# A change to a kernel

A Trainium2 kernel in raw Bass. Each change is traced through the code before it is run; then its result is given, and at the end why.

## The inputs

From the reference program:

~~~python
D_MODEL = 1024
BATCH = 1
SEQ = 1024
DEPTH = 2
CHUNK = 64
N_META = 16
N_HEADS_A = 8
HEAD_DIM = 64
D_A = N_HEADS_A * HEAD_DIM
N_IDX_HEADS = 8
IDX_DIM = HEAD_DIM
TOPK_MAX = 256
POOL_WINDOWS = (2, 4, 8, 16)
N_POOL_GROUPS = len(POOL_WINDOWS)
D_B = D_MODEL // 2
POOL_GROUP_DIM = D_B // N_POOL_GROUPS
Q_BLOCK = 128
ROPE_THETA = 10000.0
EPS = 1e-6
NEG_INF = -1e30
IN_WIDTHS = (D_A, HEAD_DIM, HEAD_DIM, D_A, D_B, D_B, N_IDX_HEADS * IDX_DIM, IDX_DIM, N_IDX_HEADS, 2 * D_MODEL)
D_IN = sum(IN_WIDTHS)
DEPTH_2 = 1
GRID_W = 64
NA_HEADS = 8
NA_KH_MAX = 8
NA_KW = 16
NA_WIDTH = NA_HEADS * HEAD_DIM
SWA_Q_HEADS = 8
SWA_KV_HEADS = 2
SWA_WINDOW = 128
SWA_BLOCK = 128
SWA_Q_WIDTH = SWA_Q_HEADS * HEAD_DIM
SWA_KV_WIDTH = SWA_KV_HEADS * HEAD_DIM
ROPE_THETA_2 = 500000.0
ROPE_DIM = HEAD_DIM // 4
D_FF = 4 * D_MODEL
IN_WIDTH = 3 * NA_WIDTH + SWA_Q_WIDTH + 2 * SWA_KV_WIDTH + 2 * D_MODEL
DEEPNORM_ALPHA = (2.0 * DEPTH_2) ** 0.25
LN_EPS = 1e-5
MASK_VALUE = -1e30
def setup_inputs(seed=0):
    out = dict(first_inputs(seed))
    for name, value in second_inputs(seed + 1).items():
        if name != "x":
            out[name + "_2"] = value
    return out
def setup_inputs(seed=0):
    import zlib
    import numpy as np
    out = dict(_drawn_inputs(seed))
    spreads = {}
    factors = {'meta_tokens': 3.588,
     'q_norm_gain': 8.0,
     'k_norm_gain': 8.0,
     'pool_b': 6.192,
     'ln0_b_2': 2.797,
     'b_in_2': 8.0,
     'na_rpb_2': 8.0,
     'swa_sink_2': 8.0,
     'w_branch_na_2': 3.879,
     'w_branch_swa_2': 4.924,
     'w_out_2': 3.046,
     'b_out_2': 3.352,
     'ln1_b_2': 2.782,
     'b_ff1_2': 7.003,
     'b_ff2_2': 3.33,
     'ln2_b_2': 2.794}
    for name, (base, spread) in spreads.items():
        noise = np.random.default_rng([zlib.crc32(name.encode()), seed]).standard_normal(out[name].shape)
        drawn = base * np.exp(spread * noise) if base else spread * noise
        out[name] = jnp.asarray(drawn.astype(out[name].dtype))
    for name, factor in factors.items():
        out[name] = (out[name] * factor).astype(out[name].dtype)
    return out
~~~

## The kernel

This version passes the check below. Parts that the changes do not touch are left out, as marked.

~~~python
from contextlib import ExitStack
import numpy as np
import concourse.bass as bass
from concourse import mybir
F32 = mybir.dt.float32
F32R = mybir.dt.float32r
ALU = mybir.AluOpType
ACT = mybir.ActivationFunctionType
P = 128
D = 1024
KC = D // P
SEQ = 1024
META = 16
T = SEQ + META
TP = 1044
PIECE1 = TP // 3
DEPTH = 2
HEADS, HD = 8, 64
CHUNK, TOPK = 64, 256
NQ = SEQ // P
WINDOWS = (2, 4, 8, 16)
EPS, LN_EPS = 1e-6, 1e-5
# ... lines 23 to 28 left out
BANK = 512
SCALE = HD ** -0.5
IDX_SCALE = (HEADS ** -0.5) * (HD ** -0.5)
Q0, K0, GA0, U0, GB0, QI0, KI0, MG0 = 0, 512, 640, 1152, 1664, 2176, 2688, 2760
# ... lines 33 to 40 left out
SCORE_COLS = _at
class Signals:
# ... lines 43 to 50 left out
    def inc(self, name, *key, by=1):
        s = self.sem(name)
        self.count[name] += by
        assert (name, *key) not in self.seen, (name, key)
        self.seen[(name, *key)] = self.count[name]
        return s, by
    def dma(self, name, *key):
        return self.inc(name, *key, by=16)
    def at(self, name, *key):
        if self.known is not None:
            return self.sem(name), self.known[(name, *key)]
        return self.sem(name), 1
def program(nc, a, known):
    ctx = ExitStack()
    with ctx:
        S = Signals(ctx, nc, known)
        def sb(name, shape, dt=F32, into=ctx):
            return into.enter_context(nc.sbuf_tensor(name, shape, dt))
        ident = sb("ident", [P, P])
# ... lines 70 to 74 left out
        qk_gain = sb("qk_gain", [P, DEPTH, 2])
# ... lines 76 to 95 left out
        tm = sb("tm", [P, 4, TP])
        H = sb("H", [P, 2, KC, TP], F32R)
        X = sb("X", [P, KC, TP])
        QS = sb("QS", [P, KC, TP], F32R)
        KK = sb("KK", [P, 2, TP], F32R)
        V = sb("V", [P, 9, HD])
        SC = sb("SC", [P, SCORE_COLS])
        def over(first, names):
            out, at = [], first
            for name, shape, dt in names:
                at = -(-at // 32) * 32
                out.append(nc.alloc_sbuf_tensor_at(name, shape, dt, offset=at))
                at += 4 * int(np.prod(shape[1:]))
            return out
        x_at, chunk = nc.sbuf_base - 4 * (2 * KC * TP + 2 * TP + 9 * HD + SCORE_COLS), 4 * TP
# ... lines 111 to 116 stand in the diff
        Q2, K2, V2, bias_e, bias_i, colmask, rowmask, swmask, trig2 = over(z_at, [
            ("Q2", [P, 2, SEQ], F32R), ("K2", [P, 2, 2, SEQ], F32R), ("V2", [P, NQ, P], F32),
            ("bias_e", [P, 2, 14, GRID], F32), ("bias_i", [P, 2, 9, GRID], F32), ("colmask", [P, 14, GRID], F32),
# ... lines 120 to 123 left out
        big = [ctx.enter_context(nc.psum_tensor(f"big{i}", [P, 3 * BANK], F32)) for i in range(2)]
        small = [ctx.enter_context(nc.psum_tensor(f"small{i}", [P, BANK], F32)) for i in range(2)]
# ... lines 126 to 130 left out
        sg_d = dram("silu_scratch", [4, P, TP])
# ... lines 132 to 135 left out
        def ps3(s, rows=slice(0, P)):
            return big[s][rows, :].rearrange("p (b n) -> p b n", b=3)[:, :, 0:PIECE1]
        def v3(ap):
            return ap.rearrange("p (b n) -> p b n", b=3)
        def ps2(s, rows=slice(0, P)):
            return big[s][rows, 0:SEQ]
        pieces1 = [(i * BANK, i * PIECE1, PIECE1) for i in range(3)]
        pieces2 = [(i * BANK, i * BANK, BANK) for i in range(2)]
        loads = []
        def wsrc(w, l, col, n, rows):
            return w[l][:, col:col + n].rearrange("(k p) n -> p k n", p=P), n, rows
        for l in range(DEPTH):
# ... lines 148 to 160 stand in the diff
                loads.append((("yb", l, m), *wsrc(a["w_branch_b"], l, m * P, P, 4)))
            for m in range(8):
                loads.append((("ma", l, m), *wsrc(a["w_in"], l, MG0 + m * P, P, 8)))
# ... lines 164 to 244 left out
        score_units = [(c, hh, j) for c in range(4) for hh in range(2) for j in range(1, NQ)]
# ... lines 246 to 259 left out
                out += [(k[0], 1, k[1]) for k in kts if k[1] < P]
            return out
        def square_sums(key, cols):
# ... lines 263 to 268 stand in the diff
        def _(sp):
            consts = [(ident[:], a["c_ident"]), (rot1[:], a["c_rot1"]), (rot2[:], a["c_rot2"]),
                      (headmean[:], a["c_headmean"]), (allmean[:], a["c_allmean"]),
# ... lines 272 to 288 left out
            for i, (dst, src) in enumerate(consts):
                sp.dma_start(dst, src, allow_slow_non_contiguous=True).then_inc(*S.dma("constants", i))
# ... lines 291 to 300 left out
        def _(pe):
            free = {0: None, 1: None}
            turn = [0]
            def claim(key, emptied_by):
                s = psum_of[key] = turn[0] % 2
                turn[0] += 1
                if free[s] is not None:
                    for e in free[s]:
                        pe.wait_ge(*S.at(*e))
                free[s] = emptied_by
                return s
            def project(job, rhs, pieces, emptied_by, parts=None):
                n = nload[job]
                _, _, cols, rows = loads[n]
                s = claim(job, emptied_by)
                pe.wait_ge(*S.at("weight_lo", n))
                w = [wsp[:, n % 2, part, :].rearrange("p (k n) -> p k n", k=KC) for part in range(2)]
                mm = None
                for k in range(rows):
                    if parts is not None:
                        pe.wait_ge(*S.at(*parts(k)))
                    for i, (wp, xp) in enumerate(((0, 0), (0, 1), (1, 0))):
                        for o, t0, width in pieces:
                            mm = pe.matmul(big[s][0:cols, o:o + width], w[wp][:, k, 0:cols],
                                           rhs(xp, k)[:, t0:t0 + width],
                                           start=(k == 0 and i == 0), stop=(k == rows - 1 and i == 2))
                mm.then_inc(*S.inc("projected", job))
            def plain(name, key, lhsT, rhs_list, pieces, emptied_by, waits, rows=P):
                s = claim((name, *key), emptied_by)
                mm = None
# ... lines 331 to 338 left out
            def attention(units):
                def scores(u):
                    if u["i"] >= 1 and u is not units[0]:
                        pe.wait_ge(*S.at("masked", u["i"] - 1))
                    mm = None
                    for part in range(2):
                        for o, w, k in u["k"][part]:
                            mm = pe.matmul(big[0][:, o:o + w], u["q"], k, start=(part == 0), stop=(part == 1))
                    mm.then_inc(*S.inc("logits", u["i"]))
                def transposes(u, prev):
# ... lines 349 to 352 left out
                    for kt, rows, _ in u["kts"]:
                        mm = pe.transpose(big[1][:, kt * P:(kt + 1) * P], Pb[:, u["i"] % 2, kt * P:(kt + 1) * P],
                                          ident[:])
                    mm.then_inc(*S.inc("turned", u["i"]))
                def values(u, index):
# ... lines 358 to 363 left out
                    for i, (kt, rows, v) in enumerate(u["kts"]):
                        mm = pe.matmul(small[u["hh"]][:, 0:HD], PT[0:rows, u["i"] % 2, kt, :], v,
# ... lines 366 to 389 left out
            for j in range(NQ + 1):
# ... lines 391 to 393 left out
                for c in range(KC):
                    mm = pe.transpose(big[s][:, c * P:c * P + rows], tm[0:rows, j % 2, c * P:(c + 1) * P],
                                      ident[0:rows, 0:rows])
                mm.then_inc(*S.inc("x_transposed", j))
            hi_lo = lambda buf: (lambda part, k: buf[:, part, k, :])
            halves = lambda buf: (lambda part, k: buf[:, 4 * part + k, :])
            for l in range(DEPTH):
                plain("mean_square", (l,), allmean[:], square_sums(("rms", l), slice(0, TP)), pieces1,
                      [("variance", "rms", l)], [("square_sum", "rms", l, 6), ("square_sum_odd", "rms", l, 7)])
                def head_norm_and_rotate(key, y, rows, sq):
                    if sq is not None:
                        plain("head_square", key, headmean[0:rows, 0:rows], [sq], pieces1,
# ... lines 406 to 412 stand in the diff
                                (lambda k: ("normed_lo", "rms", l, k)) if c == 0 else None)
# ... lines 414 to 419 stand in the diff
                pe.wait_ge(*S.at("w_copied", l))
                for j in range(1, NQ):
# ... lines 422 to 431 stand in the diff
                        for j in range(1, NQ):
                            n = visible(j)
                            s = claim(("index", l, c, hh, j), [("relued", l, c, hh, j)])
                            for part in range(2):
                                for o in range(0, n, BANK):
                                    w = min(BANK, n - o)
                                    mm = pe.matmul(big[s][:, o:o + w],
# ... lines 439 to 461 stand in the diff
                            (lambda k: ("pool_lo", l, k)) if m == 0 else None)
                for m in range(8):
                    project(("ma", l, m), hi_lo(H), pieces1, [("ma_sigmoid", l, m)])
                pe.wait_ge(*S.at("q_stacked", "q", l, 3))
                pe.wait_ge(*S.at("k_split", "k", l))
                pe.wait_ge(*S.at("v_ready", l))
# ... lines 468 to 483 left out
            def turn_values(what, c):
                s = claim(("v", what, c), [("v_ready", what, c)])
                pe.wait_ge(*S.at("v_biased", what, c))
                for kt in range(NQ):
                    mm = pe.transpose(big[s][:, kt * P:(kt + 1) * P], tm[:, (c + 1) % 2, kt * P:(kt + 1) * P], ident[:])
# ... lines 489 to 533 left out
            for t in range(NQ):
                s = claim(("final", t), [("out_copied", t)])
                pe.wait_ge(*S.at("ln_normed", 2, KC - 1))
                for c in range(KC):
# ... lines 538 to 544 stand in the diff
                if n >= 2:
                    act.wait_ge(*S.at("projected", loads[n - 2][0]))
                act.wait_ge(*S.at(f"weights{n % RAW}", n))
# ... lines 548 to 550 left out
        def act_attention(act, units, per_chunk, chunk_done):
            for k in range(len(units) + 4):
                if k < len(units):
# ... lines 554 to 559 left out
                    act.activation(Pb[:, i % 2, 0:u["n"]], Lb[:, i % 2, 0:u["n"]], ACT.Exp, bias=negmax[:, i % 4:i % 4 + 1],
                                   scale=SCALE, accum_out=rowsum[:, i % 4:i % 4 + 1]).then_inc(*S.inc("exped", i))
# ... lines 562 to 581 left out
        def _(act):
            weight_hi(act, 0)
            weight_hi(act, 1)
            def after(job):
                weight_hi(act, nload[job] + 2)
# ... lines 587 to 593 stand in the diff
                    act.activation(pool_bs[:, l, i:i + 1], pool_b[:, l, i:i + 1], ACT.Copy,
                                   scale=pool_s[:, l, i:i + 1]).then_inc(*S.inc("pool_bias", l, i))
            act.activation(sink[:, 1, :], sink[:, 0, :], ACT.Copy, scale=1.0 / SCALE).then_inc(*S.inc("sink8"))
            for j in range(NQ + 1):
                act.wait_ge(*S.at("x_transposed", j))
                t0, rows = (0, META) if j == 0 else (META + (j - 1) * P, P)
                act.activation(X[:, :, t0:t0 + rows],
                               big[j % 2][:, 0:KC * P].rearrange("p (k n) -> p k n", k=KC)[:, :, 0:rows],
                               ACT.Copy).then_inc(*S.inc("x_turned", j))
            def split_hi(name, key, dst, src, waits):
                for w in waits:
                    act.wait_ge(*S.at(*w))
                act.activation(dst, src, ACT.Copy).then_inc(*S.inc(name, *key))
            def square(key, c, x, cols, waits):
# ... lines 608 to 612 left out
                act.activation(dst, x, ACT.Square).then_inc(*S.inc("squared", *key, c))
            for l in range(DEPTH):
                for c in range(KC):
                    if l == 0:
                        waits = [("x_turned", NQ), ("x_padded",)]
                    else:
                        act.wait_ge(*S.at("residual", l - 1, c))
                        after(("out", l - 1, c))
                        waits = [("mix_lo", l - 1, 4 + c)] if 2 <= c < 4 else []
                    square(("rms", l), c, X[:, c, :], slice(0, TP), waits)
# ... lines 623 to 629 stand in the diff
                        part = slice(hh * HD, (hh + 1) * HD)
                        act.activation(dst[part, k + hh, :], src[part], ACT.Copy)\
                            .then_inc(*S.inc("q_hi", name, *key, hh))
                def split_k(name, key, src, dst_lo, dst_hi):
                    act.wait_ge(*S.at("roped", name, *key))
                    for half, dst in enumerate((dst_lo, dst_hi)):
                        act.activation(dst, src, ACT.Copy).then_inc(*S.inc("k_hi", name, *key, half))
                for c in range(5):
                    if c < 4:
                        s, x, y = psum_of[("q", l, c)], sc4[2 * (c % 2)], sc4[2 * (c % 2) + 1]
                        act.wait_ge(*S.at("projected", ("q", l, c)))
                        if c >= 2:
                            act.wait_ge(*S.at("q_stacked", "q", l, c - 2))
                        act.activation(v3(x), ps3(s), ACT.Square).then_inc(*S.inc("head_squared", "q", l, c))
                        act.activation(v3(y), ps3(s), ACT.Copy, scale=qk_gain[:, l, 0:1])\
                            .then_inc(*S.inc("raw_copied", "q", l, c))
# ... lines 646 to 649 left out
                s, lo64 = psum_of[("ki", l)], slice(0, HD)
                act.wait_ge(*S.at("projected", ("ki", l)))
                act.activation(v3(tm[lo64, 3, :]), ps3(s, lo64), ACT.Copy).then_inc(*S.inc("raw_copied", "ki", l))
# ... lines 653 to 723 stand in the diff
                    act.activation(v3(tm[:, m % 2, :]), ps3(psum_of[("mb", l, m)]), ACT.Sigmoid)\
                        .then_inc(*S.inc("mb_sigmoid", l, m))
                    after(("mb", l, m))
                    act.wait_ge(*S.at("projected", ("yb", l, m)))
# ... lines 728 to 732 left out
                for m in range(8):
                    act.wait_ge(*S.at("projected", ("ma", l, m)))
# ... lines 735 to 738 left out
                    act.dma_start(ga_d[m], tm[:, m % 2, :]).then_inc(*S.dma(f"ma_out{m % 2}", l, m))
# ... lines 740 to 748 left out
            def ln(i, c0, waits):
# ... lines 750 to 860 left out
        def _(pool):
            def lo_part(ins, name, *key):
                ins.then_inc(*S.inc(name, *key))
            def subtract(name, key, dst, src, hi, waits):
                for w in waits:
                    pool.wait_ge(*S.at(*w))
                pool.tensor_tensor(dst, src, hi.bitcast(F32), ALU.subtract).then_inc(*S.inc(name, *key))
            def weight_lo(n):
                if n < len(loads):
                    _, _, cols, rows = loads[n]
# ... lines 871 to 873 left out
            def after(job):
                weight_lo(nload[job] + 2)
# ... lines 876 to 896 left out
            def times_cos(key, dst, src, trig, waits):
                for w in waits:
                    pool.wait_ge(*S.at(*w))
                pool.tensor_tensor(dst, src, trig, ALU.mult).then_inc(*S.inc("times_cos", *key))
            def add_square(key, cols, c):
# ... lines 902 to 904 left out
                pool.tensor_tensor(total, total, tm[:, 1, cols], ALU.add).then_inc(*S.inc("square_sum_odd", *key, c))
            lo64 = slice(0, HD)
            for l in range(DEPTH):
                for c in range(3, KC if l == 0 else 0, 2):
                    add_square(("rms", l), slice(0, TP), c)
                for c in range(KC):
                    subtract("normed_lo", ("rms", l, c), H[:, 1, c, :], tm[:, 1 + c % 2, :], H[:, 0, c, :],
                             [("normed_hi", "rms", l, c)])
                x_read = [("normed", "rms", l, KC - 1), ("x_saved", l - 1, 7) if l else ("x_stored",)]
# ... lines 914 to 920 stand in the diff
                    if c >= 1:
                        x, y = sc4[2 * ((c - 1) % 2)], sc4[2 * ((c - 1) % 2) + 1]
                        times_cos(("q", l, c - 1), x, y, trig1[:, 0, :],
                                  [("raw_copied", "q", l, c - 1), ("head_square", "q", l, c - 1)])
# ... lines 925 to 939 stand in the diff
                    src, d, slot = tm[:, 0, :], 1, 1
                    while d < w:
                        dst = tm[:, slot, :]
                        pool.tensor_copy(dst[:, 0:d], src[:, 0:d]).then_inc(*S.inc("window_edge", l, g, d))
                        pool.tensor_tensor(dst[:, d:TP], src[:, d:TP], src[:, 0:TP - d], ALU.add)\
# ... lines 945 to 947 left out
                        src, d, slot = dst, 2 * d, 3 - slot
                    pool.tensor_tensor(src[:, 0:16], src[:, 0:16], edge[:, g, :], ALU.mult)\
                        .then_inc(*S.inc("window_count", l, g))
                    pool.wait_ge(*S.at("window_count", l, g))
                    pool.tensor_scalar(src, src, 1.0 / w, None, ALU.mult).then_inc(*S.inc("window_mean", l, g))
# ... lines 953 to 964 stand in the diff
                    after(("yb", l, m))
                    pool.wait_ge(*S.at("mb_sigmoid", l, m))
                    pool.wait_ge(*S.at("yb_copied", l, m))
                    y = tm[:, 2 + m % 2, :]
                    pool.tensor_tensor(y, y, tm[:, m % 2, :], ALU.mult).then_inc(*S.inc("yb_gated", l, m))
# ... lines 970 to 1009 left out
            def ln(i, c0):
# ... lines 1011 to 1086 left out
        def _(dve):
            steps = [0]
            def step(ins):
                steps[0] += 1
                ins.then_inc(*S.inc("vector_step", steps[0]))
                dve.wait_ge(*S.at("vector_step", steps[0]))
            def wait(*events):
# ... lines 1094 to 1100 stand in the diff
                wait(("rooted", *key))
                step(dve.reciprocal(out, rt))
                step(dve.tensor_tensor(rt, va, out, ALU.mult))
                step(dve.scalar_tensor_tensor(rt, rt, -0.5, out, ALU.mult, ALU.mult))
                dve.scalar_tensor_tensor(out, rt, 1.5, out, ALU.add, ALU.mult).then_inc(*S.inc("rstd", *key))
                wait(("rstd", *key))
            def rotate(key, x, y, src, sin, last=None):
                wait(("rotated", *key), ("times_cos", *key))
                dve.tensor_tensor(y, src, sin, ALU.mult).then_inc(*S.inc("rot_times_sin", *key))
                wait(("rot_times_sin", *key))
            def stack_q(name, key, src, dst):
                for hh in range(2):
                    own, other = slice(hh * HD, (hh + 1) * HD), slice((1 - hh) * HD, (2 - hh) * HD)
                    wait(("q_hi", name, *key, hh))
                    dve.tensor_tensor(dst(hh, other), src[own], dst(hh, own).bitcast(F32), ALU.subtract)\
                        .then_inc(*(S.inc("q_stacked", name, *key) if hh else S.inc("q_stacking", name, *key)))
            def split_k(name, l, src):
                wait(("k_hi", name, l, 1))
                for half in range(2):
                    dve.tensor_tensor(KK[half * HD:(half + 1) * HD, 1, :], src, KK[0:HD, 0, :].bitcast(F32), ALU.subtract)\
                        .then_inc(*(S.inc("k_split", name, l) if half else S.inc("k_splitting", name, l)))
            def attention(units, mask_waits, gate):
                for k in range(len(units) + 3):
                    if k < len(units):
# ... lines 1125 to 1129 left out
                        dve.tensor_tensor_reduce(out=Lb[:, i % 2, 0:u["n"]], in0=big[0][:, 0:u["n"]], in1=u["mask"],
                                                 scale=1.0, scalar=start, op0=ALU.add, op1=ALU.max,
# ... lines 1132 to 1139 left out
                    if 2 <= k <= len(units) + 1:
                        u, i = units[k - 2], units[k - 2]["i"]
                        s, slot = rowsum[:, i % 4:i % 4 + 1], (k - 2) // 2 % 2
# ... lines 1143 to 1149 left out
                        dve.tensor_scalar(Ob[:, slot, u["hh"] * HD:(u["hh"] + 1) * HD],
                                          small[u["hh"]][:, 0:HD],
                                          rowinv[:, i % 4:i % 4 + 1], None, ALU.mult).then_inc(*S.inc("normed_out", i))
            def add_square(key, cols, c):
                total = square_sums(key, cols)[0]
                wait(("squared", *key, c), ("square_sum", *key, c - 2) if c > 2 else ("squared", *key, 0))
                dve.tensor_tensor(total, total, tm[:, 0, cols], ALU.add).then_inc(*S.inc("square_sum", *key, c))
            def sum_x(i, c, x, event):
                if c >= 1:
                    total = square_sums(("ln", i), slice(0, SEQ))[0]
                    wait(event(c), ("x_sum", i, c - 1) if c > 1 else event(0))
                    dve.tensor_tensor(total, total if c > 1 else x(0), x(c), ALU.add).then_inc(*S.inc("x_sum", i, c))
            X0 = lambda c: X[:, c, META:META + SEQ]
            X2 = lambda c: X[:, c, 0:SEQ]
            dve.memset(X[:, :, T:TP], 0.0).then_inc(*S.inc("x_padded"))
            lo64 = slice(0, HD)
            for l in range(DEPTH):
# ... lines 1167 to 1169 left out
                rstd(("rms", l), ("mean_square", l), ps3(psum_of[("mean_square", l)]), EPS)
                for c in range(KC):
                    if c >= 2:
# ... lines 1173 to 1179 stand in the diff
                    rstd(("head", "q", l, c), ("head_square", "q", l, c), ps3(psum_of[("head_square", "q", l, c)]), EPS)
                    rotate(("q", l, c), x, v3(y), ps3(psum_of[("rotated", "q", l, c)]), v3(trig1[:, 1, :]))
                    step(dve.tensor_tensor(x, x, y, ALU.add))
                    dve.tensor_tensor(x, x, tm[:, 2, :], ALU.mult).then_inc(*S.inc("roped", "q", l, c))
                    stack_q("q", (l, c), x, lambda hh, rows: QS[rows, 2 * c + hh, :])
                rotate(("ki", l), None, v3(tm[lo64, 3, :]), ps3(psum_of[("rotated", "ki", l)], lo64), v3(trig1[lo64, 1, :]))
# ... lines 1186 to 1192 stand in the diff
                    dve.tensor_tensor(tm[:, 2, :], tm[:, 2, :], tm[:, 3, :], ALU.add)\
                        .then_inc(*S.inc("roped", "qi", l, c))
                    stack_q("qi", (l, c), tm[:, 2, :], lambda hh, rows: QIPB[rows, 2 * (c % 2) + hh, :])
                    for hh in range(2):
                        for j in range(1, NQ):
# ... lines 1198 to 1201 left out
                            if h == 0:
                                ins = dve.tensor_scalar(sc, r, w, None, ALU.mult)
                            else:
                                wait(("score_added", l, *score_units[nrelu - (NQ - 1)]))
# ... lines 1206 to 1211 stand in the diff
                    dve.memset(hidden[j], NEG).then_inc(*S.inc("hidden_keys", l, j))
                rounds = [(r, j) for r in range(TOPK // 8) for j in range(1, NQ)]
                for x in range(len(rounds) + 1):
# ... lines 1215 to 1218 left out
                            .then_inc(*S.inc("eight", l, r, j))
                    if x >= 1:
                        r, j = rounds[x - 1]
# ... lines 1222 to 1236 stand in the diff
                    dve.tensor_scalar(sc, sc, TAKEN / 2, NEG, ALU.is_gt, ALU.mult).then_inc(*S.inc("mask_made", l, j))
                for j in range(1, NQ):
                    wait(("mask_made", l, j))
                    dve.memset(hidden[j], NEG).then_inc(*S.inc("mask_ready", l, j))
                def gate(u, bank):
                    c, slot = u["c"], tm[:, 2 + u["c"] % 2, :]
                    if u["q0"] == 0:
                        wait((f"silu_in{c % 2}", l, c), ("attn_lo", l, c - 2) if c >= 2 else ("ma_out1", l, 7))
                        dve.memset(slot[:, T:TP], 0.0).then_inc(*S.inc("attn_padded", l, c))
                    wait(("out_turned", u["i"]))
                    cols = slice(u["q0"], u["q0"] + u["nq"])
# ... lines 1248 to 1250 left out
                for m in range(8):
                    t = tm[:, m % 2, :]
                    wait(("projected", ("ya", l, m)), (f"mix_in{m % 2}", "b", l, m))
# ... lines 1254 to 1256 left out
                    dve.tensor_tensor(t, t, tm[:, 2 + m % 2, :], ALU.add).then_inc(*S.inc("mixed", l, m))
# ... lines 1258 to 1265 left out
            def ln(i, c0):
                cols = slice(c0, c0 + SEQ)
# ... lines 1268 to 1408 left out
~~~

## The check

Each version is built for the chip and then run in the instruction-level simulator with its race detector on. The run must end, and the outputs must be finite and agree with the reference within bounds. A version can fail by a data race, a semaphore race, a deadlock, NaN or inf, wrong values, a read of memory that it has not written, or a refusal by the build. The simulator fills memory that was never written with NaN and refuses most reads of bytes that still belong to an earlier tile.

## Change 1, to the kernel above

~~~diff
--- before.py
+++ after.py
@@ -111,6 +111,7 @@
         z_at = x_at + KC * chunk
         QIPB, = over(x_at, [("QIPB", [P, KC, TP], F32R)])
         trig1, pw = over(x_at + 5 * chunk, [("trig1", [P, 2, TP], F32), ("pw", [P, 4, P], F32)])
+        k_roped, = over(x_at + 4 * chunk, [("k_roped", [P, TP], F32)])
         Lb, Pb, PT, Ob, mask0 = over(x_at, [("Lb", [P, 2, 1040], F32), ("Pb", [P, 2, 9 * P], F32),
                                             ("PT", [P, 2, 9, P], F32), ("Ob", [P, 2, P], F32),
                                             ("mask0", [P, visible(0)], F32)])
@@ -148,13 +149,14 @@
             for c in range(4):
                 loads.append((("q", l, c), *wsrc(a["w_in"], l, Q0 + c * P, P, 8)))
             loads.append((("ki", l), *wsrc(a["w_in"], l, KI0, 72, 8)))
+            loads.append((("kv", l), *wsrc(a["w_in"], l, K0, P, 8)))
             for c in range(4):
                 loads.append((("qi", l, c), *wsrc(a["w_in"], l, QI0 + c * P, P, 8)))
-            loads.append((("kv", l), *wsrc(a["w_in"], l, K0, P, 8)))
+            loads.append((("gatea", l, 0), *wsrc(a["w_in"], l, GA0, P, 8)))
             for g in range(4):
                 loads.append((("u", l, g), *wsrc(a["w_in"], l, U0 + g * P, P, 8)))
                 loads.append((("gateb", l, g), *wsrc(a["w_in"], l, GB0 + g * P, P, 8)))
-            for c in range(4):
+            for c in range(1, 4):
                 loads.append((("gatea", l, c), *wsrc(a["w_in"], l, GA0 + c * P, P, 8)))
             for m in range(8):
                 loads.append((("mb", l, m), *wsrc(a["w_in"], l, MG0 + D + m * P, P, 8)))
@@ -263,6 +265,7 @@
             if key == ("ln", 2):
                 return [tm[:, 2, cols], tm[:, 3, cols]]
             return [norm_sums[:, i, cols] for i in range(2)]
+        sc4 = [SC[:, i * TP:(i + 1) * TP] for i in range(4)]
         psum_of = {}
         block = ctx.enter_context(nc.Block())
         @block.sync
@@ -406,7 +409,6 @@
                               [("variance", "head", *key)], [("head_squared", *key)], rows)
                     plain("rotated", key, rot1[0:rows, 0:rows], [y], pieces1, [("rot_times_sin", *key)],
                           [("raw_copied", *key)], rows)
-                sc4 = [SC[:, i * TP:(i + 1) * TP] for i in range(4)]
                 for c in range(5):
                     if c < 4:
                         project(("q", l, c), hi_lo(H), pieces1, [("raw_copied", "q", l, c)],
@@ -414,6 +416,7 @@
                     if c >= 1:
                         head_norm_and_rotate(("q", l, c - 1), sc4[2 * ((c - 1) % 2) + 1], P, sc4[2 * ((c - 1) % 2)])
                 project(("ki", l), hi_lo(H), pieces1, [("w_copied", l)])
+                project(("kv", l), hi_lo(H), pieces1, [("v_copied", l)])
                 plain("rotated", ("ki", l), rot1[0:HD, 0:HD], [tm[0:HD, 3, :]], pieces1,
                       [("rot_times_sin", "ki", l)], [("raw_copied", "ki", l)], HD)
                 s = claim(("w", l), [("w_ready", l)])
@@ -422,10 +425,22 @@
                     mm = pe.transpose(big[s][:, j * 8:(j + 1) * 8], tm[HD:HD + 8, 3, META + j * P:META + (j + 1) * P],
                                       ident[HD:HD + 8, HD:HD + 8])
                 mm.then_inc(*S.inc("w_turned", l))
+                project(("qi", l, 0), hi_lo(H), pieces1, [("raw_copied", "qi", l, 0)])
+                head_norm_and_rotate(("k", l), sc4[1][0:HD], HD, sc4[0][0:HD])
+                s = claim(("v", l), [("v_ready", l)])
+                pe.wait_ge(*S.at("v_copied", l))
+                for kt in range(9):
+                    rows = min(P, T - kt * P)
+                    mm = pe.transpose(big[s][0:rows, kt * HD:(kt + 1) * HD], sc4[1][HD:P, kt * P:kt * P + rows],
+                                      ident[HD:P, HD:P])
+                mm.then_inc(*S.inc("v_turned", l))
                 for c in range(4):
-                    project(("qi", l, c), hi_lo(H), pieces1, [("raw_copied", "qi", l, c)])
                     plain("rotated", ("qi", l, c), rot1[:], [tm[:, 3, :]], pieces1,
                           [("rot_times_sin", "qi", l, c)], [("raw_copied", "qi", l, c)])
+                    if c < 3:
+                        project(("qi", l, c + 1), hi_lo(H), pieces1, [("raw_copied", "qi", l, c + 1)])
+                    else:
+                        project(("gatea", l, 0), hi_lo(H), pieces1, [("gatea_silu", l, 0)])
                     pe.wait_ge(*S.at("q_stacked", "qi", l, c))
                     pe.wait_ge(*S.at("k_split", "ki", l))
                     for hh in range(2):
@@ -439,23 +454,19 @@
                                                    QIPB[:, 2 * (c % 2) + hh, META + j * P:META + (j + 1) * P],
                                                    KK[:, part, o:o + w], start=(part == 0), stop=(part == 1))
                             mm.then_inc(*S.inc("index_scores", l, c, hh, j))
-                project(("kv", l), hi_lo(H), pieces1, [("v_copied", l)])
-                head_norm_and_rotate(("k", l), tm[0:HD, 3, :], HD, tm[0:HD, 0, :])
-                s = claim(("v", l), [("v_ready", l)])
-                pe.wait_ge(*S.at("v_copied", l))
-                for kt in range(9):
-                    rows = min(P, T - kt * P)
-                    mm = pe.transpose(big[s][0:rows, kt * HD:(kt + 1) * HD], tm[HD:P, 3, kt * P:kt * P + rows],
-                                      ident[HD:P, HD:P])
-                mm.then_inc(*S.inc("v_turned", l))
-                for g in range(4):
-                    project(("u", l, g), hi_lo(H), pieces1, [("u_copied", l, g)])
-                    project(("gateb", l, g), hi_lo(H), pieces1, [("gateb_silu", l, g)])
+                def pool_mix(g):
                     pe.wait_ge(*S.at("pool_weights", l))
                     plain("pool_mixed", (l, g), pw[:, g, :], [tm[:, 0, :]], pieces1, [("pool_scaled", l, g)],
                           [("pooled", l, g)])
-                for c in range(4):
+                for g in range(4):
+                    project(("u", l, g), hi_lo(H), pieces1, [("u_copied", l, g)])
+                    if g:
+                        pool_mix(g - 1)
+                    project(("gateb", l, g), hi_lo(H), pieces1, [("gateb_silu", l, g)])
+                for c in range(1, 4):
                     project(("gatea", l, c), hi_lo(H), pieces1, [("gatea_silu", l, c)])
+                    if c == 1:
+                        pool_mix(3)
                 for m in range(8):
                     project(("mb", l, m), hi_lo(H), pieces1, [("mb_sigmoid", l, m)])
                     project(("yb", l, m), halves(QIPB), pieces1, [("yb_copied", l, m)],
@@ -538,7 +549,11 @@
                     mm = pe.transpose(big[s][:, c * P:(c + 1) * P], X[:, c, t * P:(t + 1) * P], ident[:])
                 mm.then_inc(*S.inc("final_turned", t))
         def chain_temps(key):
-            return (2, 3, 0) if key[0] in ("rms", "ln") else (0, 1, 2) if key[1] == "q" else (1, 2, 0)
+            if key[0] in ("rms", "ln"):
+                return [tm[:, i, :] for i in (2, 3, 0)]
+            if key[1] == "q":
+                return [tm[:, i, :] for i in (0, 1, 2)]
+            return [tm[:, 0, :], tm[:, 1, :], sc4[2]]
         def weight_hi(act, n):
             if n < len(loads):
                 job, _, cols, rows = loads[n]
@@ -587,7 +602,7 @@
             def root(key, rows=slice(0, P), cols=TP):
                 sq, rt, _ = chain_temps(key)
                 act.wait_ge(*S.at("variance", *key))
-                act.activation(tm[rows, rt, 0:cols], tm[rows, sq, 0:cols], ACT.Sqrt).then_inc(*S.inc("rooted", *key))
+                act.activation(rt[rows, 0:cols], sq[rows, 0:cols], ACT.Sqrt).then_inc(*S.inc("rooted", *key))
             act.wait_ge(*S.at("constants_here"))
             for l in range(DEPTH):
                 for i in range(4):
@@ -623,7 +638,6 @@
                 root(("rms", l))
                 for c in range(KC):
                     split_hi("normed_hi", ("rms", l, c), H[:, 0, c, :], tm[:, 1 + c % 2, :], [("normed", "rms", l, c)])
-                sc4 = [SC[:, i * TP:(i + 1) * TP] for i in range(4)]
                 def split_q(name, key, src, dst, k, rows=2):
                     act.wait_ge(*S.at("roped", name, *key))
                     for hh in range(2):
@@ -653,71 +667,86 @@
                 act.activation(v3(tm[HD:HD + 8, 3, :]), ps3(s, slice(HD, HD + 8)), ACT.Copy)\
                     .then_inc(*S.inc("w_copied", l))
                 after(("ki", l))
+                s = psum_of[("kv", l)]
+                act.wait_ge(*S.at("projected", ("kv", l)))
+                act.wait_ge(*S.at("q_stacked", "q", l, 2))
+                act.activation(v3(sc4[0][lo64]), ps3(s, lo64), ACT.Square).then_inc(*S.inc("head_squared", "k", l))
+                act.activation(v3(sc4[1][lo64]), ps3(s, lo64), ACT.Copy, scale=qk_gain[lo64, l, 1:2])\
+                    .then_inc(*S.inc("raw_copied", "k", l))
+                act.activation(v3(sc4[1][HD:P]), ps3(s, slice(HD, P)), ACT.Copy).then_inc(*S.inc("v_copied", l))
+                after(("kv", l))
                 split_k("ki", (l,), tm[lo64, 2, :], KK[0:HD, 0, :], KK[HD:P, 0, :])
                 act.wait_ge(*S.at("w_turned", l))
                 act.activation(widx[:, 1:NQ, :],
                                big[psum_of[("w", l)]][:, 8:NQ * 8].rearrange("p (j h) -> p j h", h=8), ACT.Copy,
                                scale=IDX_SCALE).then_inc(*S.inc("w_ready", l))
-                nrelu = 0
-                for c in range(4):
+                def take_qi(c):
                     act.wait_ge(*S.at("projected", ("qi", l, c)))
                     act.wait_ge(*S.at("q_stacked", "qi", l, c - 1) if c else S.at("k_split", "ki", l))
                     act.activation(v3(tm[:, 3, :]), ps3(psum_of[("qi", l, c)]), ACT.Copy)\
                         .then_inc(*S.inc("raw_copied", "qi", l, c))
                     after(("qi", l, c))
+                def gate_a(c, slot, wait):
+                    act.wait_ge(*S.at("projected", ("gatea", l, c)))
+                    act.wait_ge(*S.at(*wait))
+                    act.activation(v3(tm[:, slot, :]), ps3(psum_of[("gatea", l, c)]), ACT.Silu)\
+                        .then_inc(*S.inc("gatea_silu", l, c))
+                    act.wait_ge(*S.at("gatea_silu", l, c))
+                    act.dma_start(sg_d[c], tm[:, slot, :]).then_inc(*S.dma(f"gate_out{c % 2}", "a", l, c))
+                    after(("gatea", l, c))
+                take_qi(0)
+                root(("head", "k", l), lo64)
+                s = psum_of[("v", l)]
+                act.wait_ge(*S.at("v_turned", l))
+                act.activation(V[:, 0:8, :], big[s][:, 0:8 * HD].rearrange("p (k d) -> p k d", k=8), ACT.Copy)\
+                    .then_inc(*S.inc("v_part", l))
+                act.activation(V[0:META, 8, :], big[s][0:META, 8 * HD:9 * HD], ACT.Copy).then_inc(*S.inc("v_ready", l))
+                nrelu = 0
+                for c in range(4):
                     if c == 0:
                         act.wait_ge(*(S.at("x_saved", l - 1, 7) if l else S.at("x_stored")))
                     split_q("qi", (l, c), tm[:, 2, :], QIPB, 2 * (c % 2))
+                    if c < 3:
+                        take_qi(c + 1)
+                    else:
+                        gate_a(0, 3, ("roped", "qi", l, 3))
                     for hh in range(2):
                         for j in range(1, NQ):
                             n = visible(j)
                             act.wait_ge(*S.at("index_scores", l, c, hh, j))
                             if nrelu >= 2:
                                 act.wait_ge(*S.at("score_added", l, *score_units[nrelu - 2]))
+                            elif nrelu == 0:
+                                act.wait_ge(*S.at("roped", "k", l))
                             act.activation(tm[:, nrelu % 2, 0:n], big[psum_of[("index", l, c, hh, j)]][:, 0:n], ACT.Relu)\
                                 .then_inc(*S.inc("relued", l, c, hh, j))
                             nrelu += 1
-                s = psum_of[("kv", l)]
-                act.wait_ge(*S.at("projected", ("kv", l)))
-                act.wait_ge(*S.at("score_added", l, *score_units[-1]))
-                act.wait_ge(*S.at("q_stacked", "qi", l, 3))
-                act.activation(v3(tm[lo64, 0, :]), ps3(s, lo64), ACT.Square).then_inc(*S.inc("head_squared", "k", l))
-                act.activation(v3(tm[lo64, 3, :]), ps3(s, lo64), ACT.Copy, scale=qk_gain[lo64, l, 1:2])\
-                    .then_inc(*S.inc("raw_copied", "k", l))
-                act.activation(v3(tm[HD:P, 3, :]), ps3(s, slice(HD, P)), ACT.Copy).then_inc(*S.inc("v_copied", l))
-                after(("kv", l))
-                root(("head", "k", l), lo64)
-                split_k("k", (l,), tm[lo64, 1, :], KK[0:HD, 0, :], KK[HD:P, 0, :])
-                s = psum_of[("v", l)]
-                act.wait_ge(*S.at("v_turned", l))
-                act.activation(V[:, 0:8, :], big[s][:, 0:8 * HD].rearrange("p (k d) -> p k d", k=8), ACT.Copy)\
-                    .then_inc(*S.inc("v_part", l))
-                act.activation(V[0:META, 8, :], big[s][0:META, 8 * HD:9 * HD], ACT.Copy).then_inc(*S.inc("v_ready", l))
-                for g in range(4):
-                    act.wait_ge(*S.at("projected", ("u", l, g)))
-                    act.wait_ge(*S.at("k_split", "k", l) if g == 0 else S.at("pool_mixed", l, g - 1))
-                    act.activation(v3(tm[:, 0, :]), ps3(psum_of[("u", l, g)]), ACT.Copy).then_inc(*S.inc("u_copied", l, g))
-                    after(("u", l, g))
-                    act.wait_ge(*S.at("projected", ("gateb", l, g)))
-                    if g:
-                        act.wait_ge(*S.at("pool_gated", l, g - 1))
-                    act.activation(v3(tm[:, 3, :]), ps3(psum_of[("gateb", l, g)]), ACT.Silu)\
-                        .then_inc(*S.inc("gateb_silu", l, g))
-                    after(("gateb", l, g))
+                act.wait_ge(*S.at("index_scores", l, 3, 1, NQ - 1))
+                split_k("k", (l,), k_roped[lo64, :], KK[0:HD, 0, :], KK[HD:P, 0, :])
+                def pool_scale(g):
                     act.wait_ge(*S.at("pool_mixed", l, g))
                     act.wait_ge(*S.at("pool_bias", l, g))
                     act.activation(v3(tm[:, 1, :]), ps3(psum_of[("pool_mixed", l, g)]), ACT.Identity,
                                    scale=pool_s[:, l, g:g + 1], bias=pool_bs[:, l, g:g + 1])\
                         .then_inc(*S.inc("pool_scaled", l, g))
                     split_hi("pool_hi", (l, g), QIPB[:, g, :], tm[:, 1, :], [("pool_gated", l, g)])
-                for c in range(4):
-                    act.wait_ge(*S.at("projected", ("gatea", l, c)))
-                    act.wait_ge(*S.at("pool_lo", l, 3) if c < 2 else S.at(f"gate_out{c % 2}", "a", l, c - 2))
-                    act.activation(v3(tm[:, c % 2, :]), ps3(psum_of[("gatea", l, c)]), ACT.Silu)\
-                        .then_inc(*S.inc("gatea_silu", l, c))
-                    act.wait_ge(*S.at("gatea_silu", l, c))
-                    act.dma_start(sg_d[c], tm[:, c % 2, :]).then_inc(*S.dma(f"gate_out{c % 2}", "a", l, c))
-                    after(("gatea", l, c))
+                for g in range(4):
+                    act.wait_ge(*S.at("projected", ("u", l, g)))
+                    act.wait_ge(*S.at("score_added", l, *score_units[-1]) if g == 0 else S.at("pool_mixed", l, g - 1))
+                    act.activation(v3(tm[:, 0, :]), ps3(psum_of[("u", l, g)]), ACT.Copy).then_inc(*S.inc("u_copied", l, g))
+                    after(("u", l, g))
+                    if g:
+                        pool_scale(g - 1)
+                    act.wait_ge(*S.at("projected", ("gateb", l, g)))
+                    act.wait_ge(*S.at("pool_gated", l, g - 1) if g else S.at("gate_out0", "a", l, 0))
+                    act.activation(v3(tm[:, 3, :]), ps3(psum_of[("gateb", l, g)]), ACT.Silu)\
+                        .then_inc(*S.inc("gateb_silu", l, g))
+                    after(("gateb", l, g))
+                act.wait_ge(*S.at("projected", ("gatea", l, 1)))
+                pool_scale(3)
+                gate_a(1, 1, ("pool_lo", l, 3))
+                gate_a(2, 0, ("pool_mixed", l, 3))
+                gate_a(3, 1, ("gate_out1", "a", l, 1))
                 for m in range(8):
                     act.wait_ge(*S.at("projected", ("mb", l, m)))
                     act.wait_ge(*S.at("yb_gated", l, m - 2) if m >= 2 else S.at(f"gate_out{m}", "a", l, m + 2))
@@ -914,7 +943,6 @@
                 load("pool_weights", (l,), pw[:, :, :], a["pool_w"][l].rearrange("g c d -> c g d"), x_read)
                 load("rotary_tables", (l,), trig1[:, :, :], a["c_trig1"], [])
                 pool.wait_ge(*S.at("rotary_tables", l))
-                sc4 = [SC[:, i * TP:(i + 1) * TP] for i in range(4)]
                 for c in range(5):
                     if c < 4:
                         after(("q", l, c))
@@ -925,15 +953,24 @@
                 after(("ki", l))
                 times_cos(("ki", l), tm[lo64, 2, :], tm[lo64, 3, :], trig1[lo64, 0, :],
                           [("raw_copied", "ki", l), ("q_stacked", "q", l, 3)])
+                after(("kv", l))
+                times_cos(("k", l), sc4[3][lo64], sc4[1][lo64], trig1[lo64, 0, :], [("raw_copied", "k", l)])
+                after(("qi", l, 0))
                 for c in range(4):
-                    after(("qi", l, c))
                     times_cos(("qi", l, c), tm[:, 2, :], tm[:, 3, :], trig1[:, 0, :],
                               [("raw_copied", "qi", l, c)])
-                after(("kv", l))
-                times_cos(("k", l), tm[lo64, 2, :], tm[lo64, 3, :], trig1[lo64, 0, :],
-                          [("rstd", "head", "k", l)])
+                    after(("qi", l, c + 1) if c < 3 else ("gatea", l, 0))
+                def pool_gate(g):
+                    pool.wait_ge(*S.at("pool_scaled", l, g))
+                    pool.wait_ge(*S.at("gateb_silu", l, g))
+                    pool.tensor_tensor(tm[:, 1, :], tm[:, 1, :], tm[:, 3, :], ALU.mult)\
+                        .then_inc(*S.inc("pool_gated", l, g))
+                    subtract("pool_lo", (l, g), QIPB[:, 4 + g, :], tm[:, 1, :], QIPB[:, g, :],
+                             [("pool_hi", l, g), ("k_split", "k", l)])
                 for g, w in enumerate(WINDOWS):
                     after(("u", l, g))
+                    if g:
+                        pool_gate(g - 1)
                     pool.wait_ge(*S.at("u_copied", l, g))
                     if g:
                         pool.wait_ge(*S.at("pool_lo", l, g - 1))
@@ -953,12 +990,8 @@
                     pool.wait_ge(*S.at("window_mean", l, g))
                     pool.tensor_tensor(tm[:, 0, :], src, tm[:, 0, :], ALU.subtract).then_inc(*S.inc("pooled", l, g))
                     after(("gateb", l, g))
-                    pool.wait_ge(*S.at("pool_scaled", l, g))
-                    pool.wait_ge(*S.at("gateb_silu", l, g))
-                    pool.tensor_tensor(tm[:, 1, :], tm[:, 1, :], tm[:, 3, :], ALU.mult)\
-                        .then_inc(*S.inc("pool_gated", l, g))
-                    subtract("pool_lo", (l, g), QIPB[:, 4 + g, :], tm[:, 1, :], QIPB[:, g, :], [("pool_hi", l, g)])
-                for c in range(4):
+                pool_gate(3)
+                for c in range(1, 4):
                     after(("gatea", l, c))
                 for m in range(8):
                     after(("mb", l, m))
@@ -1094,7 +1127,7 @@
                 for e in events:
                     dve.wait_ge(*S.at(*e))
             def rstd(key, name, src, eps, rows=slice(0, P), cols=TP):
-                va, rt, out = (tm[rows, i, 0:cols] for i in chain_temps(key))
+                va, rt, out = (t[rows, 0:cols] for t in chain_temps(key))
                 shaped = (lambda ap: v3(ap)) if cols == TP else (lambda ap: ap)
                 wait(name)
                 dve.tensor_scalar(shaped(va), src, eps, None, ALU.add).then_inc(*S.inc("variance", *key))
@@ -1173,7 +1206,6 @@
                         wait(("normed_lo", "rms", l, c - 2))
                     dve.scalar_tensor_tensor(tm[:, 1 + c % 2, :], X[:, c, :], gain[:, l, c:c + 1], tm[:, 0, :],
                                              ALU.mult, ALU.mult).then_inc(*S.inc("normed", "rms", l, c))
-                sc4 = [SC[:, i * TP:(i + 1) * TP] for i in range(4)]
                 wait(("normed_lo", "rms", l, KC - 1), ("rotary_tables", l))
                 for c in range(4):
                     x, y = sc4[2 * (c % 2)], sc4[2 * (c % 2) + 1]
@@ -1186,7 +1218,12 @@
                 dve.tensor_tensor(tm[lo64, 2, :], tm[lo64, 2, :], tm[lo64, 3, :], ALU.add)\
                     .then_inc(*S.inc("roped", "ki", l))
                 split_k("ki", l, tm[lo64, 2, :])
-                wait(("w_ready", l))
+                rstd(("head", "k", l), ("head_square", "k", l), ps3(psum_of[("head_square", "k", l)], lo64), EPS, lo64)
+                rotate(("k", l), None, v3(sc4[1][lo64]), ps3(psum_of[("rotated", "k", l)], lo64), v3(trig1[lo64, 1, :]))
+                step(dve.tensor_tensor(sc4[3][lo64], sc4[3][lo64], sc4[1][lo64], ALU.add))
+                wait(("x_saved", l - 1, 7) if l else ("x_stored",))
+                dve.tensor_tensor(k_roped[lo64, :], sc4[3][lo64], sc4[2][lo64], ALU.mult).then_inc(*S.inc("roped", "k", l))
+                wait(("w_ready", l), ("v_turned", l), ("roped", "k", l))
                 nrelu = 0
                 for c in range(4):
                     rotate(("qi", l, c), None, v3(tm[:, 3, :]), ps3(psum_of[("rotated", "qi", l, c)]), v3(trig1[:, 1, :]))
@@ -1206,6 +1243,7 @@
                                 ins = dve.scalar_tensor_tensor(sc, r, w, sc, ALU.mult, ALU.add)
                             ins.then_inc(*S.inc("score_added", l, c, hh, j))
                             nrelu += 1
+                split_k("k", l, k_roped[lo64, :])
                 hidden = {j: SC[0:HD, SCORE_AT[j] + visible(j) - CHUNK:SCORE_AT[j] + visible(j)] for j in range(1, NQ)}
                 wait(("score_added", l, *score_units[-1]))
                 for j in range(1, NQ):
@@ -1222,15 +1260,6 @@
                         sc = SC[:, SCORE_AT[j]:SCORE_AT[j] + visible(j)]
                         wait(("eight", l, r, j))
                         dve.match_replace(sc, top8[:, j, :], sc, TAKEN).then_inc(*S.inc("taken", l, r, j))
-                    if x == 3 * (NQ - 1):
-                        rstd(("head", "k", l), ("head_square", "k", l), ps3(psum_of[("head_square", "k", l)], lo64), EPS,
-                             lo64)
-                        rotate(("k", l), None, v3(tm[lo64, 1, :]), ps3(psum_of[("rotated", "k", l)], lo64),
-                               v3(trig1[lo64, 1, :]))
-                        step(dve.tensor_tensor(tm[lo64, 1, :], tm[lo64, 1, :], tm[lo64, 2, :], ALU.add))
-                        dve.tensor_tensor(tm[lo64, 1, :], tm[lo64, 1, :], tm[lo64, 0, :], ALU.mult)\
-                            .then_inc(*S.inc("roped", "k", l))
-                        split_k("k", l, tm[lo64, 1, :])
                 for j in range(1, NQ):
                     sc = SC[:, SCORE_AT[j]:SCORE_AT[j] + visible(j)]
                     wait(("taken", l, TOPK // 8 - 1, j))
~~~

### Trace

1. Hunks in order.
- New buffer `k_roped` at `x_at + 4 * chunk`, [P, TP] F32.
- `loads`: kv moves ahead of qi, and gatea 0 moves between qi 3 and u 0.
- `sc4` is hoisted.
- PE: kv after ki; qi 0, k norm/rotation and v transposes before the qi loop; each qi c+1 (or gatea 0) before index c; pool mix g-1 after u g; mix 3 after gatea 1.
- `chain_temps` returns APs; the k chain uses tm 0, tm 1 and sc4[2].
- ACT: k and v copies to sc4[0] and sc4[1], `take_qi`, `gate_a`, `pool_scale`; k split after the last index.
- Pool: k cosine to sc4[3], delayed `pool_gate`.
- DVE: k chain before the scores, its split after them; the block at `x == 3 * (NQ - 1)` is removed.

2. Placement. chunk = 4*1044 = 4176 B. `k_roped` covers 16704 to 20880 from x_at; 16704 = 522*32, while 5*chunk = 20880 rounds up to 20896 for `trig1`. No overlap if x_at is a multiple of 32. X, QS, KK and V take 33408, 33408, 8352 and 2304 B, all multiples of 32. The value of SCORE_COLS is computed in left-out lines; with visible(j) = 144+128j it would be 4592, or 18368 B, also a multiple. `QIPB` chunk 4 is the same memory as `k_roped`. No SBUF growth.

3. Does `k_roped` destroy live X? DVE waits `("x_saved", l - 1, 7) if l else ("x_stored",)` before the write, and its own last `normed` reads precede it, with `normed_lo` awaited. Index scores use only QIPB chunks 0 to 3. The next writer of chunk 4 is `pool_lo` 0, which waits `("k_split", "k", l)`, the DVE increment after the last read of `k_roped`. ACT's reads precede that through `k_hi`. Ordered.

4. sc4 contents. q 2 used sc4[0], sc4[1]; q 3 used sc4[2], sc4[3].
- ACT's k square waits `q_stacked q 2`, so both low buffers are free.
- Pool's write to sc4[3] comes after its ki cosine, which waited `q_stacked q 3`.
- rstd's write to sc4[2] is on DVE, after it issued and waited through q 3's `q_hi`; the intervening waits for later DVE results cover its own pipeline.
- `rotate` overwrites sc4[1] rows 0-63 only after `rotated` and `times_cos`; v transposes read rows 64-127, a disjoint range.
- The cosine no longer waits `head_square`: it targets sc4[3], not the squared buffer, so nothing is lost.

5. Scores write SC over all of this. The line `wait(("w_ready", l), ("v_turned", l), ("roped", "k", l))` comes first. It covers PE's v reads; `rstd` and `rotate` covered the k reads by PE and Pool. The SC overlap closes there.

6. tm during the k chain. va = tm 0, rt = tm 1. Could relu overwrite them? nrelu = 0 waits `roped k`, and nrelu = 1 follows it on ACT; later ones wait score_added two back. tm 3 holds w in rows 64-71 until `w_turned`, awaited on ACT before `take_qi(0)`, which also waits `k_split ki`. For c+1, `take_qi` waits `q_stacked qi c`, so tm 2 and tm 3 are done, and Pool's next cosine waits that raw copy.

7. PSUM claims, two back: rotated ki waits ki's `w_copied`; w waits kv's `v_copied`; qi 0 waits `rot_times_sin ki`; k head square waits `w_ready`; rotated k waits `raw_copied qi 0`; v waits `variance head k`; rotated qi 0 waits `rot_times_sin k`; qi 1 waits `v_ready`. ACT issues kv copies, ki split, w_ready, take_qi(0), root, V copies. DVE issues ki rotation, split, variance, then needs `rooted`. Each supplier precedes its consumer; no ring.

8. Can early `take_qi(1)` lock? Index 0 of c = 0 waits `rot_times_sin qi 0`; index 1 waits `raw_copied qi 1`. ACT splits qi 0, then takes qi 1, needing only `q_stacked qi 0` and the projection, both free of index results. At c = 1, qi 2 claims a slot emptied by relu (0,1,7), which ACT issued before. At c = 3 the taker is `gate_a(0, 3, roped qi 3)`, needing the gatea 0 projection, likewise claimed after relu (2,1,7). QIPB slots alternate; at c = 2 all index reads of c = 0 are implied by their relus.

9. Weights. Order is q, ki, kv, qi 0-3, gatea 0, u 0, gateb 0 through gateb 3, gatea 1-3. PE projects in that order, and ACT's and Pool's `after` calls follow it. Example: `after(ki)` prepares qi 0, needing from PE only ki projected; `after(kv)` prepares qi 1; Pool reaches it before its k cosine. `after(u3)` prepares gatea 1. The SP waits are left out and are indexed by load.

10. KK. ACT overwrites it with k after `index_scores (3,1,7)`. PE matmuls complete in order, so no ki read remains. DVE writes the low part after `k_hi`, and attention waits `k_split k`. KK's operands start at partition 0 in `k_roped[lo64]` and `KK[0:HD]`, so DVE's input quadrants match.

11. Pool phase. PE order: u0, gateb0, u1, mix0, gateb1, u2, mix1, gateb2, u3, mix2, gateb3, gatea1, mix3, gatea2, gatea3. Claims wait: u1 on u_copied 0, mix0 on gateb_silu 0, gateb1 on u_copied 1, u2 on pool_scaled 0, then the same pattern; gatea1 on pool_scaled 2, mix3 on gateb_silu 3, gatea3 on pool_scaled 3. ACT's u1 copy waits `pool_mixed 0`, obtainable since PE's u1 precedes mix0 and neither needs u_copied 1. gateb1 waits `pool_gated 0`; Pool gates 0 after `after(u1)`, whose high half ACT already made. At the end ACT waits for gatea1 projected, scales 3, splits after Pool's gate 3; Pool needs before that only the gatea 2 weight made at `after(gateb3)`. It drains.

12. Buffers there. Does window g clobber tm 1 before gate g-1 reads it? Pool waits `pool_lo g-1`, and ACT scales only after `pool_mixed g`, behind `pooled g`. tm 3: gateb 0 waits `gate_out0 a 0`, later ones `pool_gated g-1`. pw starts at about 7 chunks; `pool_lo` 3 overwrites it after `pool_scaled 3`, so after mix 3.

13. DMA semaphores. gate_out0 counts transfers 0 and 2: gateb 0 waited the first in full before the second issues. gate_out1 counts 1 and 3, with `gate_a(3, ...)` waiting transfer 1. mb 0 and 1 wait transfers 2 and 3, whose slots are 0 and 1, matching.

14. Names. `chain_temps` is used by `root` and `rstd`, both converted; ACT's `lo64` is set at ki, before use. sc4 exists before every block. Single-engine names keep their issue order, so counts resolve.

15. Riskiest access: the first score write over sc4, closed by the wait in step 5; next is `k_roped` in QIPB chunk 4, closed by the `k_split` wait. No fault was found in the printed lines; residual risk lies in left-out lines and x_at alignment. The forecast is that the version passes.

Verdict before the run: it passes the check (chance of passing: 88 in 100).

### Result

The version passed the check.

## Why change 1 passed

A near version failed with a data race:

~~~text
RaceCondition: Single-core race (core 0)
WRITE(tm) without proper synchronization with prior op READ(tm) which is Pool instruction #73, but this WRITE is only synchronized with Pool instructions through #72.
Prior Instruction I-24788 :  PL TensorTensor wait:S[k_split]>=2 out=[dt.float32r@QIPB_49_set+4176:[[8352, 128], [1, 1044]]] in=[dt.float32@tm_set+1044:[[4176, 128], [1, 1044]], dt.float32@QIPB_49_set:[[8352, 128], [1, 1044]]] op=AluOpType.subtract  update:S[pool_lo]++1
Current Instruction I-24790 :  PL TensorCopy wait:S[u_copied]>=2 out=[dt.float32@tm_set+1044:[[4176, 128], [1, 1]]] in=[dt.float32@tm_set:[[4176, 128], [1, 1]]]  update:S[window_edge]++1
~~~

From that version to this one:

~~~diff
--- before.py
+++ after.py
@@ -973,4 +973,6 @@
                         pool_gate(g - 1)
                     pool.wait_ge(*S.at("u_copied", l, g))
+                    if g:
+                        pool.wait_ge(*S.at("pool_lo", l, g - 1))
                     src, d, slot = tm[:, 0, :], 1, 1
                     while d < w:
~~~

The easiest place to break is tm slot 1 after `pool_gate(g - 1)` moved directly in front of window g on Pool. The gate ends in a subtract that reads `tm[:, 1, :]` as `pool_lo`; the window's first `tensor_copy` writes slot 1.

The near version lacks `pool.wait_ge(*S.at("pool_lo", l, g - 1))`. Its message names that pair: the subtract, Pool #73, reads tm+1044, which is slot 1, and writes QIPB+4176, which is chunk 4, so g = 0. The TensorCopy waits only `u_copied>=2` and writes tm+1044 for g = 1. Pool is covered through #72, the gating multiply, since the subtract's wait for `pool_hi` follows `pool_gated`. `u_copied` 1 does not help, because ACT makes it after `pool_mixed` 0, before `pool_scale(0)`.

The rule behind the message: a write by a Pool instruction must be ordered, by a wait or an explicit drain, after an earlier Pool instruction's read of the same bytes. The Trainium skill's page "GPSIMD Engine Reference" warns about consecutive Pool instructions where a different core wrote the partitions. Both operands here start at partition 0, so each core meets its own partitions. Harm on a chip was not run.

The next ACT write to slot 1 waits `pool_mixed` g, behind `pooled` g.

The trace in hindsight. The forecast was right. Step 12 decided it: it asked whether window g clobbers tm 1 before the gate is done and closed the question with "Pool waits `pool_lo g-1`", the very line the near version lacks. One remark in step 4 is false: it says that the k cosine no longer waits `head_square` and used to target the squared buffer. The removed lines show that it waited `("rstd", "head", "k", l)` and wrote tm 2, the chain's root buffer; the squares were in tm 0. Its conclusion still holds, because sc4[3] is not one of the chain's buffers. No other false step was found. Recounted: chunk is 4176 B, the visible widths for j = 1 to 7 sum to 4592 columns or 18368 B, and the PSUM claims of steps 7, 8 and 11 stand two back as written. Step 15 ranked the score write over sc4 and `k_roped` as riskiest and passed over the tm 1 pair; both closings hold in the code. Step 2 took `visible(j)` and SCORE_COLS from left-out lines, step 9 left the SP waits unread; the pass settles both for the simulator only.

To carry over. When a block is moved in front of another on the same Pool queue, check that the second block's first write waits for the first block's last read of that buffer, not merely for an earlier instruction of it.
